# A change to a kernel

A Trainium2 kernel in raw Bass for eight cores. Each change is traced through the code before it is run; then its result is given, and at the end why.

## The inputs

From the reference program:

~~~python
D_MODEL = 1024
BATCH = 2
SEQ = 8192
DEPTH = 1
GRID_W = 64
HEAD_DIM = 64
A_Q_HEADS = 8
A_KV_HEADS = 2
A_GROUP = A_Q_HEADS // A_KV_HEADS
A_WIDTH = A_Q_HEADS * HEAD_DIM
B_HEADS = 4
B_V_DIM = 2 * HEAD_DIM
B_WIDTH = B_HEADS * B_V_DIM
ROPE_THETA = 10000.0
AXIAL_THETA = 10000.0
Q_BLOCK = 128
NORM_EPS = 1e-6
D_FF = -(-8 * D_MODEL // (3 * 256)) * 256
SPLIT_SIZES = (
    A_Q_HEADS * HEAD_DIM,
    A_KV_HEADS * HEAD_DIM,
    A_KV_HEADS * HEAD_DIM,
    B_HEADS * 2 * HEAD_DIM,
    B_HEADS * 2 * HEAD_DIM,
    B_HEADS * B_V_DIM,
    D_MODEL,
    D_MODEL,
)
IN_WIDTH = sum(SPLIT_SIZES)
def setup_inputs(seed: int = 0) -> dict:
    key = jax.random.key(seed)
    ks = jax.random.split(key, 20)
    def nrm(k, shape, scale):
        return jax.random.normal(k, shape, jnp.float32) * scale
    def gain(k, shape):
        return 1.0 + 0.02 * jax.random.normal(k, shape, jnp.float32)
    return {
        "x": nrm(ks[0], (BATCH, SEQ, D_MODEL), 1.0),
        "norm_mix": gain(ks[1], (DEPTH, D_MODEL)),
        "w_in": nrm(ks[2], (DEPTH, D_MODEL, IN_WIDTH), D_MODEL ** -0.5),
        "q_norm_a": gain(ks[3], (DEPTH, HEAD_DIM)),
        "k_norm_a": gain(ks[4], (DEPTH, HEAD_DIM)),
        "lambda_q1": nrm(ks[5], (DEPTH, HEAD_DIM), 0.1),
        "lambda_k1": nrm(ks[6], (DEPTH, HEAD_DIM), 0.1),
        "lambda_q2": nrm(ks[7], (DEPTH, HEAD_DIM), 0.1),
        "lambda_k2": nrm(ks[8], (DEPTH, HEAD_DIM), 0.1),
        "subln_b": gain(ks[9], (DEPTH, B_V_DIM)),
        "w_proj_a": nrm(ks[10], (DEPTH, A_WIDTH, D_MODEL), A_WIDTH ** -0.5),
        "w_proj_b": nrm(ks[11], (DEPTH, B_WIDTH, D_MODEL), B_WIDTH ** -0.5),
        "w_out": nrm(ks[12], (DEPTH, D_MODEL, D_MODEL), D_MODEL ** -0.5),
        "norm_ffn": gain(ks[13], (DEPTH, D_MODEL)),
        "w_gate_ffn": nrm(ks[14], (DEPTH, D_MODEL, D_FF), D_MODEL ** -0.5),
        "w_up_ffn": nrm(ks[15], (DEPTH, D_MODEL, D_FF), D_MODEL ** -0.5),
        "w_down_ffn": nrm(ks[16], (DEPTH, D_FF, D_MODEL), D_FF ** -0.5),
        "norm_final": gain(ks[17], (D_MODEL,)),
    }
~~~

## The kernel

This version passes the check below. Parts that the changes do not touch are left out, as marked.

~~~python
import math
from collections import namedtuple
from contextlib import ExitStack
import numpy as np
import concourse.bass as bass
import concourse.mybir as mybir
from concourse.bass_utils import run_bass_kernel_spmd
F32 = mybir.dt.float32
BF16 = mybir.dt.bfloat16
AF = mybir.ActivationFunctionType
ALU = mybir.AluOpType
AX = mybir.AxisListType
S = 8192
D = 1024
# ... lines 15 to 18 left out
NVEC = 3 * 1024 + 2 * 64 + 256
SBUF_FIRST = 16512
SBUF_END = 229368
NT = S // 128
NQ = NOWN // 128
# ... lines 24 to 27 left out
def bc_mid(ap2d, h):
    (ps, pn), (s, n) = ap2d.ap
    return bass.AP(ap2d.tensor, ap2d.offset, [[ps, pn], [0, h], [s, n]])
def bc_last(ap2d, n):
    (ps, pn), (s, h) = ap2d.ap
    return bass.AP(ap2d.tensor, ap2d.offset, [[ps, pn], [s, h], [0, n]])
def bc_heads(ap3d, h):
    (ps, pn), (s0, n0), (s1, n1) = ap3d.ap
    return bass.AP(ap3d.tensor, ap3d.offset, [[ps, pn], [s0, n0], [0, h], [s1, n1]])
def heads(ap, h):
    return ap.rearrange("p (h d) -> p h d", h=h)
def wview(w, p=128):
    return w.ap().rearrange("(c p) n -> p c n", p=p)
# ... lines 41 to 53 left out
def Sems(nc, es, prefix, names):
    return namedtuple("Sems", names)(*[es.enter_context(nc.semaphore(prefix + n)) for n in names.split()])
def build_program():
    nc = bass.Bass("TRN2", target_bir_lowering=False)
    def din(name, shape, dt=F32):
        return nc.dram_tensor(name, shape, dt, kind="ExternalInput")
    x_all = din("x_all", [S, D])
    tab_all = din("tab_all", [S, 256])
    w_kv = din("w_kv", [D, 1280])
    w_q = din("w_q", [D, 1024])
    w_g = din("w_g", [D, 2048])
# ... lines 65 to 70 left out
    vecs = din("vecs", [1, NVEC])
    subln_col = din("subln_col", [128, 1])
    ident_in = din("ident", [128, 128])
    out = nc.dram_tensor("out", [NOWN, D], F32, kind="ExternalOutput")
    kT_scr = nc.dram_tensor("kT_scr", [128, 5 * S], BF16, kind="Internal")
    vA_scr = nc.dram_tensor("vA_scr", [128, 64 * 130], BF16, kind="Internal")
    vB_scr = nc.dram_tensor("vB_scr", [128, 64 * 512], BF16, kind="Internal")
    g_scr = nc.dram_tensor("g_scr", [NOWN, 2048], BF16, kind="Internal")
    r_scr = nc.dram_tensor("r_scr", [16, 1024], F32, kind="Internal")
    x2_scr = nc.dram_tensor("x2_scr", [NOWN, D], F32, kind="Internal")
    with ExitStack() as es:
        es.enter_context(nc.allow_low_precision("bf16 matmul operands, fp32 accumulation"))
        PS = [es.enter_context(nc.psum_tensor(f"ps{i}", [128, 1024], F32)) for i in range(4)]
        m = SbufMap(nc, SBUF_FIRST)
        vec_b = m.put("vec_b", [128, NVEC], F32)
        ident_f = m.put("ident_f", [128, 128], F32)
        ident = m.put("ident_b", [128, 128], BF16)
# ... lines 88 to 90 left out
        cst = m.put("cst", [128, 16], F32)
        lam_w = m.put("lam_w", [128, 128], F32)
        U1 = m.put("U1", [128, 8, NOWN], BF16)
        U2 = m.put("U2", [128, 12 * NOWN], BF16)
        stage_off = m.off
        gmix_b = vec_b[:, 0:1024]
        gffn_b = vec_b[:, 1024:2048]
        gfin_b = vec_b[:, 2048:3072]
        gq_b = vec_b[:, 3072:3136]
        gk_b = vec_b[:, 3136:3200]
        neglam_col = cst[:, 4:5]
        gcol = cst[:, 5:6]
        eps_col = eps_t[:, 0:1]
        qT_all = U1
        h2T = U1
        oaT = U2[0:64, 0:8 * NOWN].rearrange("p (h n) -> p h n", h=8)
        obT = U2[:, 8 * NOWN:12 * NOWN].rearrange("p (h n) -> p h n", h=4)
        aT = U2[:, 0:22 * 1024].rearrange("p (k n) -> p k n", k=22)
# ... lines 109 to 129 stand in the diff
            dve.tensor_scalar(out=cst[:, 4:5], in0=cst[:, 4:5], scalar1=-LAMBDA_INIT, scalar2=None, op0=ALU.add)
            dve.tensor_scalar(out=cst[:, 5:6], in0=cst[:, 5:6], scalar1=1.0 - LAMBDA_INIT, scalar2=None, op0=ALU.mult).then_inc(c.dve, 1)
        def const_act(act):
            act.wait_ge(c.dve, 2)
            act.activation(out=cst[:, 2:4], in_=cst[:, 0:2], func=AF.Exp).then_inc(c.act, 1)
        NG = NT // 4
        m = SbufMap(nc, stage_off)
        k_xt = m.many(5, "xt", [128, D], F32)
        k_junk = m.put("xjunk", [128, D], BF16)
        k_xg = m.many(3, "xg", [128, D], BF16)
        k_xT = m.many(3, "xT", [128, 8, 128], BF16)
        assert m.off - stage_off >= 16384 + 16640
        k_tab = m.many(3, "tab", [128, 4, 256], F32)
        k_t1 = m.put("t1", [128, 512], F32)
        k_t2 = m.put("t2", [128, 512], F32)
        zA_off = m.off
        k_zA = m.many(2, "zA", [128, 4, 128], F32)
        k_kg = m.put("kg", [128, 4, 128], F32)
# ... lines 148 to 154 left out
        k_rs = m.put("xrs", [128, 64], F32)
        k_postB = m.many(4, "kpostB", [128, 512], BF16)
        postA_off = m.off
        k_postA = m.many(2, "kpostA", [128, 4, 128], BF16)
        vstA = m.many(2, "vstA", [128, 4, 130], BF16)
        Wg = m.put("Wg", [128, 8, 2048], BF16)
        xT_own = U2[:, 0:16384].rearrange("p (t c n) -> p t c n", t=16, c=8)
        Wq = U2[:, 16384:24576].rearrange("p (c n) -> p c n", c=8)
        U1f = U1[:].rearrange("p c n -> p (c n)")
        Wkv = U1f[:, 0:10240].rearrange("p (c n) -> p c n", c=8)
        kst = [U1f[:, 10240:12800].rearrange("p (b n) -> p b n", b=5), U1f[:, 12800:15360].rearrange("p (b n) -> p b n", b=5)]
        vstB = m.many(2, "vstB", [128, 4, 512], BF16)
        kv_end = m.off
        kx = [es.enter_context(nc.semaphore(f"k_xin{i}")) for i in range(5)]
        kt = [es.enter_context(nc.semaphore(f"k_tab{i}")) for i in range(3)]
        kko = [es.enter_context(nc.semaphore(f"k_kout{i}")) for i in range(2)]
        kvo = [es.enter_context(nc.semaphore(f"k_vout{i}")) for i in range(2)]
        k = Sems(nc, es, "k_", "w wq wg ones ssq lnx rsx xg xT xTe z vB zA vA kg sqA hsum hln hrs t2 postB u2 usum postA kT kTe gx")
        KT_SEQ = []
# ... lines 174 to 188 stand in the diff
                    pool.wait_ge(kx[t % 5], 16 * (t // 5 + 1))
# ... lines 190 to 201 stand in the diff
                    pool.tensor_tensor(out=heads(k_kg[:].rearrange("p t c -> p (t c)"), 8), in0=heads(k_zA[g % 2][:].rearrange("p t c -> p (t c)"), 8),
                                       in1=bc_mid(gk_b, 8), op=ALU.mult).then_inc(k.kg, 1)
        def kv_load_tab(sp, g):
            if g >= 3:
                if g - 3 < NG:
                    sp.wait_ge(k.postB, 4 * (g - 2))
                    sp.wait_ge(k.u2, g - 2)
                else:
                    sp.wait_ge(q.postB, 4 * (g - 3 - NG + 1))
                    sp.wait_ge(q.tabx, g - 3 - NG + 1)
            r0 = (g % NG) * 512
            sp.dma_start(out=k_tab[g % 3][:], in_=tab_all.ap()[r0:r0 + 512, :].rearrange("(t p) c -> p t c", p=128)).then_inc(kt[g % 3], 16)
        def kv_store_kT(sp, g):
            sp.wait_ge(k.kTe, 1 + max(kt_place("A", g), kt_place("B", 2 * g + 1)))
            sp.dma_start(out=kT_scr.ap().rearrange("p (b n) -> p b n", b=5)[:, :, g * 512:(g + 1) * 512], in_=kst[g % 2]).then_inc(kko[g % 2], 16)
        def kv_sp(sp):
            for it in range(NT + 12):
                t = it
                if t < NT:
                    if t >= 5:
                        sp.wait_ge(k.xg, t - 4)
# ... lines 223 to 229 stand in the diff
                if it >= 12 and it % 4 == 0 and it // 4 - 3 < NG:
                    g = it // 4 - 3
                    sp.wait_ge(k.vA, 4 * (g + 1))
                    sp.dma_start(out=vA_scr.ap()[:, g * 520:(g + 1) * 520], in_=vstA[g % 2][:].rearrange("p t c -> p (t c)")).then_inc(kvo[g % 2], 16)
                    sp.wait_ge(k.vB, 4 * (g + 1))
                    sp.dma_start(out=vB_scr.ap()[:, g * 2048:(g + 1) * 2048], in_=vstB[g % 2][:].rearrange("p t c -> p (t c)")).then_inc(kvo[g % 2], 16)
                    if g < NG - 1:
                        kv_store_kT(sp, g)
        def kv_z(t):
            zs = t % 2
            return PS[2 * zs][:, 0:512], PS[2 * zs][:, 512:1024], PS[2 * zs + 1][:, 0:256]
        def kv_pe_T(pe, t):
            pe.wait_ge(k.xg, t + 1)
            if t >= 1:
                pe.wait_ge(k.xTe, t)
            for cc in range(8):
                ins = pe.transpose(pT_ap[:, cc * 128:(cc + 1) * 128], k_xg[t % 3][:, cc * 128:(cc + 1) * 128], ident[:])
            ins.then_inc(k.xT, 1)
        def kv_pe_kT(pe, e):
            _, kind, n = KT_SEQ[e]
            if kind == "B":
                pe.wait_ge(k.postB, 2 * n + 2)
            else:
                pe.wait_ge(k.postA, n + 1)
            if e >= 1:
                pe.wait_ge(k.kTe, e)
            if kind == "B":
                for b in range(4):
                    for j in range(2):
                        o = (2 * b + j) * 128
                        ins = pe.transpose(pKT_ap[:, o:o + 128], k_postB[(2 * n + j) % 4][:, b * 128:(b + 1) * 128], ident[:])
            else:
                for j in range(4):
# ... lines 263 to 271 stand in the diff
                    kv_pe_T(pe, t + 1)
                if t < NT:
                    zvB, zkB, zA = kv_z(t)
                    xT = kv_xT(t)
                    pe.wait_ge(k.xTe, t + 1)
                    if t >= 2:
                        pe.wait_ge(k.vB, t - 1)
                        pe.wait_ge(k.vA, t - 1)
                        pe.wait_ge(k.t2, t - 1)
                    for cc in range(8):
                        pe.matmul(zvB, lhsT=xT[:, cc, :], rhs=Wkv[:, cc, 0:512], start=(cc == 0), stop=(cc == 7))
                        pe.matmul(zkB, lhsT=xT[:, cc, :], rhs=Wkv[:, cc, 512:1024], start=(cc == 0), stop=(cc == 7))
                        ins = pe.matmul(zA, lhsT=xT[:, cc, :], rhs=Wkv[:, cc, 1024:1280], start=(cc == 0), stop=(cc == 7))
                    ins.then_inc(k.z, 1)
                if t >= NT:
                    continue
                for e in range(len(KT_SEQ)):
                    if KT_SEQ[e][0] == it:
                        kv_pe_kT(pe, e)
        def kv_pe_rest(pe, it):
            for e in range(len(KT_SEQ)):
                if KT_SEQ[e][0] == it:
                    kv_pe_kT(pe, e)
        def kv_act_xT(act, t):
# ... lines 296 to 298 left out
            act.activation(out=kv_xT(t)[:].rearrange("p c n -> p (c n)") if t >= NQ else kv_xT(t).rearrange("p c n -> p (c n)"),
                           in_=pT_ap, func=AF.Copy).then_inc(k.xTe, 1)
        def kv_act_ssq(act, t):
# ... lines 302 to 305 left out
            if t % 4 == 3:
# ... lines 307 to 311 left out
                act.activation(out=k_ln[:], in_=k_ss[:, four], func=AF.Ln, scale=1.0 / D, bias=eps_col).then_inc(k.lnx, 1)
                act.wait_ge(k.lnx, g + 1)
                act.activation(out=k_rs[:, four], in_=k_ln[:], func=AF.Exp, scale=-0.5).then_inc(k.rsx, 1)
        def kv_act_kT(act, e):
            _, kind, n = KT_SEQ[e]
            g = n // 2 if kind == "B" else n
            act.wait_ge(k.kT, e + 1)
            if g >= 2 and not (kind == "B" and n % 2 == 1):
                act.wait_ge(kko[g % 2], 16 * (g // 2))
            if kind == "B":
                c0 = (n % 2) * 256
                act.activation(out=kst[g % 2][:, 1:5, c0:c0 + 256], in_=pKT_ap.rearrange("p (b n) -> p b n", b=4), func=AF.Copy).then_inc(k.kTe, 1)
            else:
                act.activation(out=kst[g % 2][:, 0, :], in_=pKT_ap[:, 0:512], func=AF.Copy).then_inc(k.kTe, 1)
        def kv_act_norm(act, g):
            act.wait_ge(k.zA, 4 * (g + 1))
            if g >= 1:
                act.wait_ge(k.hsum, g)
            act.activation(out=k_sqA[:], in_=k_zA[g % 2][:].rearrange("p t c -> p (t c)"), func=AF.Square).then_inc(k.sqA, 1)
        def kv_act_hrs(act, g):
            act.wait_ge(k.hsum, g + 1)
            if g >= 1:
                act.wait_ge(k.hrs, g)
            act.activation(out=k_hs[:, 8:16], in_=k_hs[:, 0:8], func=AF.Ln, scale=1.0 / 64, bias=eps_col).then_inc(k.hln, 1)
            act.wait_ge(k.hln, g + 1)
            if g >= 1:
# ... lines 338 to 344 stand in the diff
            for it in range(NT + 8):
                if it + 1 < NT:
                    kv_act_xT(act, it + 1)
                t = it - 1
                if 0 <= t < NT:
                    g = t // 4
                    act.wait_ge(k.z, t + 1)
                    if t % 4 == 0 and g >= 2:
                        act.wait_ge(kvo[g % 2], 32 * (g // 2))
                    act.activation(out=vstB[g % 2][:, t % 4, :], in_=kv_z(t)[0], func=AF.Copy, scale=k_rs[:, t:t + 1]).then_inc(k.vB, 1)
                if it >= 5 and it % 4 == 1 and (it - 5) // 4 < NG:
                    kv_act_norm(act, (it - 5) // 4)
                for e in range(len(KT_SEQ)):
                    if KT_SEQ[e][0] == it - 1 and it - 1 < NT:
                        kv_act_kT(act, e)
                if it >= 6 and it % 4 == 2 and (it - 6) // 4 < NG:
# ... lines 361 to 372 stand in the diff
                    rs = k_rs[:, t:t + 1]
                    tab = k_tab[g % 3]
                    dve.wait_ge(k.z, t + 1)
                    dve.wait_ge(k.rsx, g + 1)
                    if j == 0 and g >= 2:
                        dve.wait_ge(kvo[g % 2], 32 * (g // 2))
                        dve.wait_ge(k.kg, g - 1)
                        dve.wait_ge(k.sqA, g - 1)
                    dve.tensor_scalar(out=k_zA[g % 2][:, j, :], in0=zA[:, 0:128], scalar1=rs, scalar2=None, op0=ALU.mult).then_inc(k.zA, 1)
                    dve.tensor_scalar(out=heads(vstA[g % 2][:, j, :], 2)[:, :, 0:64], in0=heads(zA[:, 128:256], 2), scalar1=rs, scalar2=None,
                                      op0=ALU.mult).then_inc(k.vA, 1)
                    if j == 0:
                        dve.wait_ge(kt[g % 3], 16 * (g // 3 + 1))
                    if t >= 1:
                        dve.wait_ge(k.postB, t)
                    z3, t13, t23 = heads(zkB, 8), heads(k_t1[:], 8), heads(k_t2[:], 8)
                    tc, ts = tab[:, j, 128:192], tab[:, j, 192:256]
# ... lines 390 to 394 left out
                    if t >= 4:
                        dve.wait_ge(k.kT, kt_place("B", (t - 4) // 2) + 1)
                    dve.tensor_tensor(out=k_postB[t % 4][:], in0=k_t1[:], in1=k_t2[:], op=ALU.add).then_inc(k.postB, 1)
                if it >= 5 and it % 4 == 1 and (it - 5) // 4 < NG:
# ... lines 399 to 418 left out
                if it >= 6 and it % 4 == 2 and (it - 6) // 4 < NG:
                    g = (it - 6) // 4
                    dve.wait_ge(k.usum, g + 1)
                    dve.wait_ge(k.hrs, g + 1)
                    if g >= 2:
                        dve.wait_ge(k.kT, kt_place("A", g - 2) + 1)
                    dve.tensor_tensor(out=heads(k_postA[g % 2][:].rearrange("p t c -> p (t c)"), 8), in0=heads(k_u1[:], 8),
                                      in1=bc_last(k_hs[:, 16:24], 64), op=ALU.mult).then_inc(k.postA, 1)
        q_uq = SbufMap(nc, zA_off).put("uq", [128, 4, 512], F32)
        q_tabx = SbufMap(nc, u2_off).put("tabx", [128, 4, 128], F32)
        q_postA = SbufMap(nc, postA_off).put("qpostA", [128, 4, 512], BF16)
        m = SbufMap(nc, kv_end)
        q_hs = m.put("q_hs", [128, 96], F32)
        q_postB = k_postB
        q_sq = k_sqA
        gst = vstB
        gx = m.put("gx", [128, 128], F32)
# ... lines 436 to 459 stand in the diff
            pool.wait_ge(k.gx, 1)
            pool.wait_ge(k.usum, NG)
            for g in range(NQ // 4):
                pool.wait_ge(kt[(NG + g) % 3], 16 * ((NG + g) // 3 + 1))
                if g >= 1:
                    pool.wait_ge(q.tA, 4 * g)
# ... lines 466 to 477 stand in the diff
        def qg_pe_qT(pe, e):
            _, kind, n = QT_SEQ[e]
            if kind == "B":
                pe.wait_ge(q.postB, 2 * n + 2)
            else:
                pe.wait_ge(q.postA, n // 2 + 1)
            if e >= 1:
                pe.wait_ge(q.qTe, e)
            for b in range(4):
                for j in range(2):
                    o = (2 * b + j) * 128
                    src = q_postB[(2 * n + j) % 4][:, b * 128:(b + 1) * 128] if kind == "B" else q_postA[:, (2 * n + j) % 4, b * 128:(b + 1) * 128]
# ... lines 490 to 496 stand in the diff
                    Z, xT = q_Z[it % 2], xT_own[:, it]
                    if it < 2:
                        pe.wait_ge(k.vB, NT)
                        pe.wait_ge(k.t2, NT)
                    else:
                        pe.wait_ge(q.sq, it - 1)
                        pe.wait_ge(q.tA, it - 1)
                        pe.wait_ge(q.tB, it - 1)
                    for cc in range(8):
                        pe.matmul(Z[:, 0:512], lhsT=xT[:, cc, :], rhs=Wq[:, cc, 0:512], start=(cc == 0), stop=(cc == 7))
                        ins = pe.matmul(Z[:, 512:1024], lhsT=xT[:, cc, :], rhs=Wq[:, cc, 512:1024], start=(cc == 0), stop=(cc == 7))
                    ins.then_inc(q.z, 1)
                if it < 8:
# ... lines 510 to 525 stand in the diff
            if qq == 0:
                if t < 2:
# ... lines 528 to 534 stand in the diff
            act.wait_ge(q.qT, e + 1)
            if e == 0:
                act.wait_ge(k.z, NT)
                act.wait_ge(kko[0], 16 * (NG // 2))
                act.wait_ge(kko[1], 16 * (NG // 2))
            act.activation(out=qT_all[:, b0:b0 + 4, n * 256:(n + 1) * 256], in_=pKT_ap.rearrange("p (b n) -> p b n", b=4), func=AF.Copy).then_inc(q.qTe, 1)
        def qg_act(act):
            gate = 0
            for it in range(NQ + 4):
                if it < NQ:
                    act.wait_ge(q.z, it + 1)
                    if it == 0:
                        act.wait_ge(k.hsum, NG)
                    else:
                        act.wait_ge(q.hsum, it)
                    act.activation(out=q_sq[:], in_=q_Z[it % 2][:, 0:512], func=AF.Square, scale=k_rs[:, it:it + 1]).then_inc(q.sq, 1)
                if it < 8:
                    for e in range(len(KT_SEQ)):
                        if KT_SEQ[e][0] == NT + it:
                            kv_act_kT(act, e)
                if it >= 4 and it % 4 == 0:
                    g = it // 4 - 1
                    act.wait_ge(q.hsum, 4 * (g + 1))
                    if g >= 1:
                        act.wait_ge(q.postA, g)
# ... lines 560 to 576 stand in the diff
            for it in range(NQ + 1):
                if it < NQ:
                    g, j = it // 4, it % 4
                    Z = q_Z[it % 2]
                    rs = k_rs[:, it:it + 1]
                    tab = k_tab[(NG + g) % 3]
                    dve.wait_ge(q.sq, it + 1)
                    if j == 0 and g >= 1:
                        dve.wait_ge(q.hln, g)
                    dve.tensor_reduce(out=q_hs[:, 8 * j:8 * j + 8], in_=heads(q_sq[:], 8), axis=AX.X, op=ALU.add).then_inc(q.hsum, 1)
                    t13, t23 = heads(k_t1[:], 8), heads(k_t2[:], 8)
                    z3 = heads(Z[:, 512:1024], 8)
                    tc, ts = tab[:, j, 128:192], tab[:, j, 192:256]
                    if j == 0:
                        dve.wait_ge(kt[(NG + g) % 3], 16 * ((NG + g) // 3 + 1))
                    if it == 0:
                        dve.wait_ge(k.postB, NT)
                    else:
# ... lines 595 to 600 left out
                    if it < 4:
                        dve.wait_ge(k.kT, kt_place("B", NT // 2 - 2 + it // 2) + 1)
                    else:
                        dve.wait_ge(q.qT, qt_place("B", (it - 4) // 2) + 1)
# ... lines 605 to 618 left out
                if it % 4 == 3:
# ... lines 620 to 622 left out
                    if g >= 1:
                        dve.wait_ge(q.qT, qt_place("A", 2 * g - 1) + 1)
                    else:
                        dve.wait_ge(k.kT, len(KT_SEQ))
                        dve.wait_ge(kvo[0], 32 * (NG // 2))
                        dve.wait_ge(kvo[1], 32 * (NG // 2))
                    dve.tensor_tensor(out=heads(q_postA[:].rearrange("p t c -> p (t c)"), 32), in0=heads(q_uq[:].rearrange("p t c -> p (t c)"), 32),
                                      in1=bc_last(q_hs[:, 64:96], 64), op=ALU.mult).then_inc(q.postA, 1)
        def after_kv(e):
            e.wait_ge(kvo[0], 32 * (NG // 2))
            e.wait_ge(kvo[1], 32 * (NG // 2))
            e.wait_ge(kko[0], 16 * (NG // 2))
            e.wait_ge(kko[1], 16 * (NG // 2))
        def after_qg(e):
            after_kv(e)
            e.wait_ge(q.qTe, len(QT_SEQ))
            e.wait_ge(q.g, 4 * NQ)
            e.wait_ge(q.gst, 4 * NQ)
# ... lines 641 to 646 left out
        for i in range(2):
            kTs.append(m.put(f"kTs{i}", [128, S], BF16))
            Vs.append(m.put(f"Vs{i}", [128, 64 * 130], BF16))
# ... lines 650 to 657 left out
        accL = m.many(2, "accL", [128, 512], F32)
        sel_f = m.put("sel_f", [128, 128], F32)
        Sb = [PS[0], PS[1]]
        O_lo, O_hi = PS[2], PS[3]
        O_ap = PS[2]
        L0_ap, LB_ap = PS[3][:, 0:512], PS[3][:, 512:1024]
        slot_of = {0: 0, 1: 0, 2: 0, 3: 0, 4: 1, 5: 0, 6: 1, 7: 0}
        loads_of = {0: 1, 1: 1, 2: 1, 3: 1, 4: 1, 5: 2, 6: 2, 7: 3}
        akv = [es.enter_context(nc.semaphore(f"a_kv{i}")) for i in range(2)]
        a = Sems(nc, es, "a_", "s p pv lb acc sel oc oev lev rl rout rb oaT L0 L1 lnl r ddx dds dsq ss lnv rsf obT")
        AT_L1, AT_R, AT_DD, AT_SS, AT_RS, AT_OB = 3, 5, 9, 15, 17, 20
        def at_load(sp, u):
            sl = slot_of[u]
            if u < 4:
                sp.dma_start(out=kTs[sl][:], in_=kT_scr.ap()[:, 0:S]).then_inc(akv[sl], 16)
                sp.dma_start(out=Vs[sl][:], in_=vA_scr.ap()).then_inc(akv[sl], 16)
            else:
                sp.dma_start(out=kTs[sl][:], in_=kT_scr.ap()[:, (u - 3) * S:(u - 2) * S]).then_inc(akv[sl], 16)
# ... lines 676 to 684 stand in the diff
                sp.wait_ge(a.rl, ch + 1)
                sp.dma_start(out=r_scr.ap()[ch:ch + 1, :], in_=l_f[64:65, :]).then_inc(a.rout, 16)
                sp.wait_ge(a.rout, 16 * (ch + 1))
                if ch >= 1:
                    sp.wait_ge(a.oaT, ch)
                sp.dma_start(out=dd[0:64, :], in_=bass.AP(r_scr, ch * 1024, [[0, 64], [1, 1024]])).then_inc(a.rb, 16)
            for u in (5, 6, 7):
                done = 3 if u == 5 else u - 2 if u == 6 else 5
                sp.wait_ge(a.pv, (done + 1) * 256)
                at_load(sp, u)
        def at_pe_scores(pe, g):
            u, qc, t = g // 256, (g // 64) % 4, g % 64
            sl = slot_of[u]
            Sg = Sb[g % 2]
            if g % 256 == 0:
                pe.wait_ge(akv[sl], 32 * loads_of[u])
            if g >= 2:
# ... lines 702 to 757 left out
        def at_act_recip(act, n):
# ... lines 759 to 764 left out
            act.activation(out=l_f[:], in_=PS[3][:], func=AF.Ln).then_inc(a.lnl, 1)
            act.wait_ge(a.lnl, n + 1)
            act.activation(out=l_f[:], in_=l_f[:], func=AF.Exp, scale=-1.0).then_inc(a.r, 1)
        def at_act_rs(act, n):
# ... lines 769 to 771 left out
            act.activation(out=lnv[:], in_=L0_ap, func=AF.Ln, scale=1.0 / 128, bias=eps_col).then_inc(a.lnv, 1)
# ... lines 773 to 775 left out
            act.activation(out=rs_f[:], in_=lnv[:], func=AF.Exp, scale=-0.5).then_inc(a.rsf, 1)
        def at_act(act):
            after_qg(act)
            for g in range(NSTEP):
# ... lines 780 to 786 left out
                act.activation(out=p_sb[g % NPB][:], in_=Sb[g % 2][:], func=AF.Exp, scale=0.125).then_inc(a.p, 1)
# ... lines 788 to 883 left out
        mx = [es.enter_context(nc.semaphore(f"m_xin{i}")) for i in range(NP3)]
        mg = [es.enter_context(nc.semaphore(f"m_gin{i}")) for i in range(NP3)]
        mo = [es.enter_context(nc.semaphore(f"m_out{i}")) for i in range(2)]
        p = Sems(nc, es, "m_", "wpa wpb wout ya yb tab ysum yT ypT xo x2 ssq lnx rsx h2 h2tr h2T")
        def mix_pool(pool):
            after_at(pool)
            pool.dma_start(out=Wpa[:], in_=wview(w_pa, 64)).then_inc(p.wpa, 16)
            pool.dma_start(out=Wpb[:], in_=wview(w_pb)).then_inc(p.wpb, 16)
            pool.dma_start(out=Wout[:], in_=wview(w_out)).then_inc(p.wout, 16)
# ... lines 893 to 908 left out
        def mix_pe(pe):
            after_at(pe)
            YA, YB, XO = PS[0], PS[1], PS[2]
            for s_ in range(NQ + 4):
# ... lines 913 to 943 left out
                if 0 <= t < NQ:
# ... lines 945 to 947 left out
                    for cc in range(8):
                        ins = pe.transpose(pT3_ap[:, cc * 128:(cc + 1) * 128], m_yb[t % 2][:, cc * 128:(cc + 1) * 128], ident[:])
                    ins.then_inc(p.yT, 1)
                t = s_ - 4
                if 0 <= t < NQ:
# ... lines 953 to 955 left out
                    for cc in range(8):
                        ins = pe.transpose(pKT_ap[:, cc * 128:(cc + 1) * 128], m_h2[t % 2][:, cc * 128:(cc + 1) * 128], ident[:])
                    ins.then_inc(p.h2tr, 1)
        def mix_act(act):
            after_at(act)
            for s_ in range(NQ + 4):
                t = s_ - 3
                if 0 <= t < NQ:
# ... lines 964 to 971 left out
                    act.activation(out=st[:, 1:2], in_=st[:, 0:1], func=AF.Ln, scale=1.0 / D, bias=eps_col).then_inc(p.lnx, 1)
                    act.wait_ge(p.lnx, t + 1)
                    act.activation(out=st[:, 2:3], in_=st[:, 1:2], func=AF.Exp, scale=-0.5).then_inc(p.rsx, 1)
# ... lines 975 to 984 left out
        def mix_dve(dve):
            after_at(dve)
            YA, YB, XO = PS[0], PS[1], PS[2]
# ... lines 988 to 1031 left out
        fx = [es.enter_context(nc.semaphore(f"f_xin{i}")) for i in range(2)]
        fo = [es.enter_context(nc.semaphore(f"f_out{i}")) for i in range(2)]
        fg = [es.enter_context(nc.semaphore(f"f_wg{i}")) for i in range(2)]
        f = Sems(nc, es, "f_", "wd gu e a y x3 ssq lnx rsx o")
        NIDX = 12
        WIDTH = [512, 512, 512, 512, 512, 256]
        def ff_pairs(idx):
            return 44 * (idx // 6) + 8 * (idx % 6)
        def ff_pool(pool):
            after_mix(pool)
            for idx in range(NIDX):
                i, sc = idx % 2, idx % 6
                w, c0 = WIDTH[sc], sc * 512
                if idx >= 2:
                    pool.wait_ge(f.gu, ff_pairs(idx - 1))
                pool.dma_start(out=Wgs[i][:, :, 0:w], in_=wview(w_gate)[:, :, c0:c0 + w]).then_inc(fg[i], 16)
                pool.dma_start(out=Wus[i][:, :, 0:w], in_=wview(w_up)[:, :, c0:c0 + w]).then_inc(fg[i], 16)
                if idx == 0:
                    pool.dma_start(out=Wd[:], in_=wview(w_down)).then_inc(f.wd, 16)
# ... lines 1051 to 1066 left out
        def ff_pe(pe):
            after_mix(pe)
            n = 0
            for idx in range(NIDX):
                grp, sc, i = idx // 6, idx % 6, idx % 2
                pe.wait_ge(fg[i], 32 * (idx // 2 + 1))
                for kk in range(WIDTH[sc] // 128):
                    cols = slice(kk * 128, (kk + 1) * 128)
                    for hf in range(2):
                        GU = PS[n % 2]
# ... lines 1077 to 1085 left out
                if sc == 5:
                    for tt in range(8):
                        t = grp * 8 + tt
                        Y = PS[2 + t % 2]
# ... lines 1090 to 1100 left out
        def ff_act(act):
            after_mix(act)
            n = 0
            for grp in range(2):
                for _ in range(44):
# ... lines 1106 to 1108 left out
                    act.activation(out=f_e[n % 2][:], in_=PS[n % 2][:, 0:512], func=AF.Silu).then_inc(f.e, 1)
                    n += 1
                for tt in range(8):
# ... lines 1112 to 1118 left out
                    act.activation(out=f_st[:, 1:2], in_=f_st[:, 0:1], func=AF.Ln, scale=1.0 / D, bias=eps_col).then_inc(f.lnx, 1)
                    act.wait_ge(f.lnx, t + 1)
                    act.activation(out=f_st[:, 2:3], in_=f_st[:, 1:2], func=AF.Exp, scale=-0.5).then_inc(f.rsx, 1)
        def ff_dve(dve):
            after_mix(dve)
            n = 0
            for grp in range(2):
                for j in range(44):
                    kk, hf = j // 2, j % 2
                    dve.wait_ge(f.e, n + 1)
                    if grp == 1 and j == 0:
                        dve.wait_ge(f.y, 8)
                    dve.tensor_tensor(out=aT[:, kk, hf * 512:(hf + 1) * 512], in0=f_e[n % 2][:], in1=PS[n % 2][:, 512:1024], op=ALU.mult).then_inc(f.a, 1)
                    n += 1
                for tt in range(8):
                    t = grp * 8 + tt
                    i = t % 2
                    dve.wait_ge(f.y, t + 1)
                    dve.wait_ge(fx[i], 16 * (t // 2 + 1))
                    if t >= 1:
                        dve.wait_ge(f.o, t)
                    dve.tensor_tensor(out=f_x3[:], in0=PS[2 + t % 2][:], in1=f_x2[i][:], op=ALU.add).then_inc(f.x3, 1)
                    dve.wait_ge(f.rsx, t + 1)
                    if t >= 2:
# ... lines 1143 to 1149 stand in the diff
        mix_sp(sp)
        ff_sp(sp)
        kv_pool(pool)
        qg_pool(pool)
        mix_pool(pool)
        ff_pool(pool)
        kv_pe(pe)
        qg_pe(pe)
# ... lines 1158 to 1164 stand in the diff
        mix_act(act)
        ff_act(act)
        const_dve(dve)
        kv_dve(dve)
        qg_dve(dve)
        at_dve(dve)
        mix_dve(dve)
        ff_dve(dve)
    return nc
_NC_CACHE = {}
def _rope_tab(ang):
    c, s = np.cos(ang), np.sin(ang)
    return np.concatenate([c, c], axis=1), np.concatenate([-s, s], axis=1)
def _host_inputs(inputs):
    f = lambda a: np.ascontiguousarray(np.asarray(a, dtype=np.float32))
    x = f(inputs["x"])
    w_in = f(inputs["w_in"])[0]
    w_kv = np.concatenate([w_in[:, 1792:2304], w_in[:, 1280:1792], w_in[:, 512:640], w_in[:, 640:768]], axis=1)
    order = [0, 4, 1, 5, 2, 6, 3, 7]
    aq = np.concatenate([w_in[:, h * 64:(h + 1) * 64] for h in order], axis=1)
    w_q = np.concatenate([aq, w_in[:, 768:1280]], axis=1)
    w_g = w_in[:, 2304:4352]
    vecs = np.concatenate([f(inputs["norm_mix"])[0], f(inputs["norm_ffn"])[0], f(inputs["norm_final"]),
# ... lines 1188 to 1199 left out
    common = {
        "w_kv": np.ascontiguousarray(w_kv), "w_q": np.ascontiguousarray(w_q), "w_g": np.ascontiguousarray(w_g),
        "w_pa": f(inputs["w_proj_a"])[0], "w_pb": f(inputs["w_proj_b"])[0], "w_out": f(inputs["w_out"])[0],
        "w_gate": f(inputs["w_gate_ffn"])[0], "w_up": f(inputs["w_up_ffn"])[0], "w_down": f(inputs["w_down_ffn"])[0],
        "vecs": np.ascontiguousarray(vecs), "subln_col": np.ascontiguousarray(f(inputs["subln_b"])[0][:, None]),
        "ident": np.eye(128, dtype=np.float32),
    }
    in_maps = []
    for c in range(8):
# ... lines 1209 to 1213 left out
        in_maps.append(m)
# ... lines 1215 to 1226 left out
~~~

## The check

Each version is built for the chip and then run in the instruction-level simulator with its race detector on. The run must end, and the outputs must be finite and agree with the reference within bounds. A version can fail by a data race, a semaphore race, a deadlock, NaN or inf, wrong values, a read of memory that it has not written, or a refusal by the build. The simulator fills memory that was never written with NaN and refuses most reads of bytes that still belong to an earlier tile.

## Change 1, to the kernel above

~~~diff
--- before.py
+++ after.py
@@ -109,21 +109,26 @@
         pT_ap = PS[1][:, 512:1024].bitcast(BF16)
         pKT_ap = PS[3][:, 512:1024].bitcast(BF16)
         pT3_ap = PS[3][:, 0:512].bitcast(BF16)
-        c = Sems(nc, es, "c_", "loaded dve act")
+        c = Sems(nc, es, "c_", "idin gmix loaded ident dve act")
         def const_sp(sp):
-            sp.dma_start(out=vec_b[:], in_=bass.AP(vecs, 0, [[0, 128], [1, NVEC]])).then_inc(c.loaded, 16)
-            sp.dma_start(out=ident_f[:], in_=ident_in.ap()).then_inc(c.loaded, 16)
+            sp.dma_start(out=ident_f[:], in_=ident_in.ap()).then_inc(c.idin, 16)
+            sp.dma_start(out=vec_b[:, 0:1024], in_=bass.AP(vecs, 0, [[0, 128], [1, 1024]])).then_inc(c.gmix, 16)
+        def const_rest_sp(sp):
+            sp.dma_start(out=vec_b[:, 1024:NVEC], in_=bass.AP(vecs, 1024, [[0, 128], [1, NVEC - 1024]])).then_inc(c.loaded, 16)
             sp.dma_start(out=cst[:, 5:6], in_=subln_col.ap()).then_inc(c.loaded, 16)
         def const_dve(dve):
             dve.memset(ones_f[:], 1.0)
             dve.memset(ones_b[:], 1.0)
             dve.memset(eps_t[:], EPS)
-            dve.wait_ge(c.loaded, 48)
-            dve.tensor_copy(ident[:], ident_f[:])
+            dve.wait_ge(c.idin, 16)
+            dve.tensor_copy(ident[:], ident_f[:]).then_inc(c.ident, 1)
+        def const_lam_dve(dve):
+            dve.wait_ge(c.loaded, 32)
             dve.tensor_tensor(out=lam_w[:, 0:64], in0=vec_b[:, 3200:3264], in1=vec_b[:, 3264:3328], op=ALU.mult)
             dve.tensor_tensor(out=lam_w[:, 64:128], in0=vec_b[:, 3328:3392], in1=vec_b[:, 3392:3456], op=ALU.mult).then_inc(c.dve, 1)
             dve.wait_ge(c.dve, 1)
             dve.tensor_reduce(out=cst[:, 0:2], in_=lam_w[:].rearrange("p (a n) -> p a n", a=2), axis=AX.X, op=ALU.add).then_inc(c.dve, 1)
+        def const_lam2_dve(dve):
             dve.wait_ge(c.act, 1)
             dve.tensor_tensor(out=cst[:, 4:5], in0=cst[:, 3:4], in1=cst[:, 2:3], op=ALU.subtract).then_inc(c.dve, 1)
             dve.wait_ge(c.dve, 3)
@@ -174,15 +179,18 @@
         for it in range(NT + 8):
             if it % 2 == 1 and 0 <= (it - 3) // 2 < NT // 2 and it >= 3:
                 KT_SEQ.append((it, "B", (it - 3) // 2))
-            if it % 4 == 0 and it >= 8 and (it - 8) // 4 < NG:
+            if it % 4 == 0 and it >= 8 and (it - 8) // 4 < NG - 1:
                 KT_SEQ.append((it, "A", (it - 8) // 4))
+            if it == NT + 2:
+                KT_SEQ.append((it, "A", NG - 1))
         def kt_place(kind, n):
             return [x[1:] for x in KT_SEQ].index((kind, n))
         def kv_xT(t):
             return xT_own[:, t] if t < NQ else k_xT[t % 3]
         def kv_pool(pool):
-            pool.dma_start(out=Wkv, in_=wview(w_kv)).then_inc(k.w, 16)
-            pool.wait_ge(c.loaded, 48)
+            for c0, c1 in ((0, 512), (512, 1024), (1024, 1280)):
+                pool.dma_start(out=Wkv[:, :, c0:c1], in_=wview(w_kv)[:, :, c0:c1]).then_inc(k.w, 16)
+            pool.wait_ge(c.gmix, 16)
             for it in range(NT + 5):
                 t = it
                 if t < NT:
@@ -190,12 +198,14 @@
                     if t >= 3:
                         pool.wait_ge(k.xT, t - 2)
                     pool.tensor_tensor(out=k_xg[t % 3][:], in0=k_xt[t % 5][:], in1=gmix_b, op=ALU.mult).then_inc(k.xg, 1)
-                if it == 8:
-                    pool.dma_start(out=Wq, in_=wview(w_q)).then_inc(k.wq, 16)
-                if it == 16:
-                    pool.dma_start(out=Wg[:], in_=wview(w_g)).then_inc(k.wg, 16)
+                if 10 <= it < 18:
+                    pool.dma_start(out=Wq[:, it - 10, :], in_=wview(w_q)[:, it - 10, :]).then_inc(k.wq, 16)
+                if 20 <= it < 60 and it % 5 == 0:
+                    pool.dma_start(out=Wg[:, it // 5 - 4, :], in_=wview(w_g)[:, it // 5 - 4, :]).then_inc(k.wg, 16)
                 if it >= 8 and it % 4 == 0:
                     g = it // 4 - 2
+                    if g == 0:
+                        pool.wait_ge(c.loaded, 32)
                     pool.wait_ge(k.zA, 4 * (g + 1))
                     if g >= 1:
                         pool.wait_ge(k.u2, g)
@@ -223,7 +233,12 @@
                         sp.wait_ge(k.ssq, t - 4)
                     sp.dma_start(out=k_xt[t % 5][:], in_=x_all.ap()[t * 128:(t + 1) * 128, :]).then_inc(kx[t % 5], 16)
                 if it == 0:
+                    const_sp(sp)
+                if it == 3:
+                    sp.wait_ge(k.w, 48)
                     kv_load_tab(sp, 0)
+                    const_rest_sp(sp)
+                if it == 7:
                     kv_load_tab(sp, 1)
                 if it >= 12 and it % 4 == 0:
                     kv_load_tab(sp, it // 4 - 1)
@@ -263,9 +278,9 @@
                     ins = pe.transpose(pKT_ap[:, j * 128:(j + 1) * 128], k_postA[n % 2][:, j, :], ident[:])
             ins.then_inc(k.kT, 1)
         def kv_pe(pe):
-            pe.wait_ge(c.dve, 1)
+            pe.wait_ge(c.ident, 1)
             kv_pe_T(pe, 0)
-            pe.wait_ge(k.w, 16)
+            pe.wait_ge(k.w, 48)
             for it in range(NT + 8):
                 t = it
                 if t + 1 < NT:
@@ -338,7 +353,7 @@
                 act.wait_ge(k.postA, g)
             act.activation(out=k_hs[:, 16:24], in_=k_hs[:, 8:16], func=AF.Exp, scale=-0.5).then_inc(k.hrs, 1)
         def kv_act(act):
-            act.wait_ge(c.dve, 1)
+            act.wait_ge(c.ident, 1)
             for t in range(4):
                 kv_act_ssq(act, t)
             kv_act_xT(act, 0)
@@ -361,12 +376,16 @@
                     kv_act_hrs(act, (it - 6) // 4)
                 if it + 4 < NT:
                     kv_act_ssq(act, it + 4)
+                if it == 10:
+                    const_act(act)
         def kv_dve(dve):
             dve.memset(vstA[0][:], 1.0)
             dve.memset(vstA[1][:], 1.0).then_inc(k.ones, 1)
             dve.wait_ge(k.ones, 1)
             for it in range(NT + 8):
                 t = it - 1
+                if it == 9:
+                    const_lam_dve(dve)
                 if 0 <= t < NT:
                     g, j = t // 4, t % 4
                     _, zkB, zA = kv_z(t)
@@ -436,24 +455,31 @@
         qout = [es.enter_context(nc.semaphore(f"q_gout{i}")) for i in range(2)]
         q = Sems(nc, es, "q_", "z g gst sq hsum hln hrs tabx tB postB tA usum postA qT qTe")
         q_Z = [PS[0], PS[2]]
-        q_G = [PS[1][:, 0:512], PS[3][:, 0:512]]
-        QG_AFTER = [3 * (j + 1) for j in range(NQ)]
+        q_G = [PS[1][:, 0:512], PS[3][:, 0:512], PS[1][:, 512:1024]]
+        QG_AFTER = [3 * (j + 1) for j in range(NQ)] + [52, 56, 60, 64]
         QT_SEQ = []
         for it in range(NQ + 4):
-            if it % 2 == 1 and it >= 3 and (it - 3) // 2 < NQ // 2:
-                QT_SEQ.append((it, "B", (it - 3) // 2))
-            if it % 4 == 2 and it >= 6 and (it - 6) // 4 < NQ // 4:
-                QT_SEQ.append((it, "A", 2 * ((it - 6) // 4)))
-                QT_SEQ.append((it, "A", 2 * ((it - 6) // 4) + 1))
+            if it % 2 == 0 and 6 <= it <= NQ:
+                QT_SEQ.append((it, "B", it // 2 - 1))
+            if it in (4, 5):
+                QT_SEQ.append((it, "B", it - 4))
+            if it % 2 == 1 and 5 <= it <= NQ + 1:
+                QT_SEQ.append((it, "A", (it - 5) // 2))
+            if it == NQ + 2:
+                QT_SEQ.append((it, "A", 7))
         def qt_place(kind, n):
             return [x[1:] for x in QT_SEQ].index((kind, n))
         def qg_sp(sp):
             kv_load_tab(sp, NG + 2)
             for n2 in range(NQ):
-                if n2 == 4:
+                if n2 == 1:
                     kv_store_kT(sp, NG - 1)
                 if n2 == 6:
                     kv_load_tab(sp, NG + 3)
+                if n2 == 8:
+                    after_kv(sp)
+                    sp.wait_ge(k.z, NT)
+                    at_load(sp, 0)
                 sp.wait_ge(q.gst, 4 * (n2 + 1))
                 sp.dma_start(out=g_scr.ap()[n2 * 128:(n2 + 1) * 128, :], in_=gst[n2 % 2][:].rearrange("p t c -> p (t c)")).then_inc(qout[n2 % 2], 16)
         def qg_pool(pool):
@@ -466,12 +492,14 @@
                 pool.tensor_tensor(out=q_tabx[:], in0=k_tab[(NG + g) % 3][:, :, 0:128], in1=bc_mid(gx[:], 4), op=ALU.mult).then_inc(q.tabx, 1)
         def qg_pe_gate(pe, n):
             t, qq = n // 4, n % 4
-            G = q_G[n % 2]
+            G = q_G[n % 3]
             if n == 0:
-                pe.wait_ge(k.wg, 16)
+                pe.wait_ge(k.wg, 128)
                 pe.wait_ge(k.vA, NT)
-            if n >= 2:
-                pe.wait_ge(q.gst, n - 1)
+            if n == 2:
+                pe.wait_ge(k.xTe, NT)
+            if n >= 3:
+                pe.wait_ge(q.gst, n - 2)
             for cc in range(8):
                 ins = pe.matmul(G, lhsT=xT_own[:, t, cc, :], rhs=Wg[:, cc, qq * 512:(qq + 1) * 512], start=(cc == 0), stop=(cc == 7))
             ins.then_inc(q.g, 1)
@@ -490,7 +518,7 @@
                     ins = pe.transpose(pKT_ap[:, o:o + 128], src, ident[:])
             ins.then_inc(q.qT, 1)
         def qg_pe(pe):
-            pe.wait_ge(k.wq, 16)
+            pe.wait_ge(k.wq, 128)
             gate = 0
             for it in range(NQ + 4):
                 if it < NQ:
@@ -510,16 +538,13 @@
                     kv_pe_rest(pe, NT + it)
                     if it == 7:
                         pe.wait_ge(k.kTe, len(KT_SEQ))
-                upto = QG_AFTER[it] if it < NQ else 48 + 4 * (it - NQ + 1)
-                while gate < upto:
+                qg_pe_gate(pe, gate)
+                for e in range(len(QT_SEQ)):
+                    if QT_SEQ[e][0] == it:
+                        qg_pe_qT(pe, e)
+                for gate in range(gate + 1, QG_AFTER[it]):
                     qg_pe_gate(pe, gate)
-                    gate += 1
-                for e in range(len(QT_SEQ)):
-                    if QT_SEQ[e][0] == it - 2:
-                        qg_pe_qT(pe, e)
-            for e in range(len(QT_SEQ)):
-                if QT_SEQ[e][0] > NQ + 1:
-                    qg_pe_qT(pe, e)
+                gate = QG_AFTER[it]
         def qg_act_gate(act, n):
             t, qq = n // 4, n % 4
             act.wait_ge(q.g, n + 1)
@@ -528,7 +553,7 @@
                     act.wait_ge(kvo[t], 32 * (NG // 2))
                 else:
                     act.wait_ge(qout[t % 2], 16 * (t // 2))
-            act.activation(out=gst[t % 2][:, qq, :], in_=q_G[n % 2], func=AF.Sigmoid, scale=k_rs[:, t:t + 1]).then_inc(q.gst, 1)
+            act.activation(out=gst[t % 2][:, qq, :], in_=q_G[n % 3], func=AF.Sigmoid, scale=k_rs[:, t:t + 1]).then_inc(q.gst, 1)
         def qg_act_qT(act, e):
             _, kind, n = QT_SEQ[e]
             b0 = 4 if kind == "B" else 0
@@ -560,17 +585,15 @@
                     act.activation(out=q_hs[:, 32:64], in_=q_hs[:, 0:32], func=AF.Ln, scale=1.0 / 64, bias=eps_col).then_inc(q.hln, 1)
                     act.wait_ge(q.hln, g + 1)
                     act.activation(out=q_hs[:, 64:96], in_=q_hs[:, 32:64], func=AF.Exp, scale=-0.5).then_inc(q.hrs, 1)
-                upto = QG_AFTER[it] if it < NQ else 48 + 4 * (it - NQ + 1)
-                while gate < upto:
+                qg_act_gate(act, gate)
+                for e in range(len(QT_SEQ)):
+                    if QT_SEQ[e][0] == it:
+                        qg_act_qT(act, e)
+                for gate in range(gate + 1, QG_AFTER[it]):
                     qg_act_gate(act, gate)
-                    gate += 1
-                for e in range(len(QT_SEQ)):
-                    if QT_SEQ[e][0] == it - 2:
-                        qg_act_qT(act, e)
-            for e in range(len(QT_SEQ)):
-                if QT_SEQ[e][0] > NQ + 1:
-                    qg_act_qT(act, e)
+                gate = QG_AFTER[it]
         def qg_dve(dve):
+            const_lam2_dve(dve)
             dve.tensor_copy(gx[:, 0:64], gq_b)
             dve.tensor_copy(gx[:, 64:96], vec_b[:, 3104:3136])
             dve.tensor_copy(gx[:, 96:128], vec_b[:, 3072:3104]).then_inc(k.gx, 1)
@@ -676,9 +699,6 @@
                 sp.dma_start(out=Vs[sl][:, 0:64 * 128].rearrange("p (t c) -> p t c", c=128),
                              in_=vB_scr.ap().rearrange("p (t c) -> p t c", c=512)[:, :, (u - 4) * 128:(u - 3) * 128]).then_inc(akv[sl], 16)
         def at_sp(sp):
-            after_kv(sp)
-            sp.wait_ge(k.z, NT)
-            at_load(sp, 0)
             after_qg(sp)
             at_load(sp, 4)
             for ch in range(16):
@@ -1143,7 +1163,6 @@
                         dve.wait_ge(fo[i], 16 * (t // 2))
                     dve.scalar_tensor_tensor(out=f_o[i][:], in0=f_x3[:], scalar=f_st[:, 2:3], in1=gfin_b, op0=ALU.mult, op1=ALU.mult).then_inc(f.o, 1)
         sp, pool, pe, act, dve = nc.sync, nc.gpsimd, nc.tensor, nc.scalar, nc.vector
-        const_sp(sp)
         kv_sp(sp)
         qg_sp(sp)
         at_sp(sp)
@@ -1158,7 +1177,6 @@
         at_pe(pe)
         mix_pe(pe)
         ff_pe(pe)
-        const_act(act)
         kv_act(act)
         qg_act(act)
         at_act(act)
~~~

### Trace

1. The hunks.
 - Constants: `c.loaded` (48) is split into `c.idin`, `c.gmix`, `c.loaded` (32) and `c.ident`. The lambda work becomes `const_lam_dve` and `const_lam2_dve`.
 - `KT_SEQ`: A15 moves from trip 68 to 66.
 - Pool: `Wkv` in 3 DMAs, `Wq` in 8, `Wg` in 8, with `k.w` 48, `k.wq` 128, `k.wg` 128.
 - SP: constants and table loads are spread over trips 0, 3 and 7.
 - PE and ACT start on `c.ident`. `const_act` moves to ACT trip 10, `const_lam_dve` to DVE trip 9.
 - qg: gates get a third bank, `PS[1][:, 512:1024]`. `QT_SEQ` is rebuilt. `kv_store_kT(sp, NG - 1)` moves to n2 = 1, `at_load(sp, 0)` to n2 = 8. `const_lam2_dve` opens `qg_dve`.

2. Do the counts match the increments? `c.loaded` takes two DMAs of 16 (the rest of `vec_b`, and `cst[:, 5:6]`), and both readers wait for 32. `k.w` takes 3 x 16 and is waited at 48 only. `Wq` runs for it = 10..17, indices 0..7, total 128. `Wg` runs for it = 20, 25, ..., 55, `it // 5 - 4` = 0..7, total 128. Every wait is for the full total, so no partial count stands for a particular DMA. The fp32 to bf16 cast stays on gpsimd, which the Trainium skill's DMA page requires. Partition stays dim 0 in each slice.

3. Who writes each constant before it is read? Pool reads `gmix_b` (columns 0..1023) after `c.gmix`. `gk_b` lies in the late part; its printed first use, at Pool it = 8, is preceded by `pool.wait_ge(c.loaded, 32)`. `ident` and `eps_t` come from DVE: the memsets precede the copy that increments `c.ident`, and DVE is strict FIFO. `gq_b` is read in `qg_dve`, after DVE's own `c.loaded` wait. If an omitted line waited for 48 it would hang, but none is printed.

4. Can the start deadlock? Pool issues three DMAs with no wait, so `k.w` reaches 48 alone. SP at trip 0 issues xt[0], ident, gmix; trip 3 waits for 48, then loads table 0 and the rest. Trip 7 needs `k.xg` 3 and `k.ssq` 3. Pool's xg(0..2) have no `k.xT` wait, and ACT does four ssq first. DVE wants table 1 at t = 4, whose load depends on nothing DVE produces there. No cycle.

5. The lambda chain: DVE trip 9 sets `c.dve` to 2; ACT trip 10 waits for 2. DVE up to trip 8 needs z(7), kT B1 (PE trip 5, evicted by ACT trip 6) and hrs 0 (ACT trip 6), all before ACT's block. `const_lam2_dve` waits `c.act`, then raises 3 and waits for it. The final cst writes precede every q.postB on DVE, so a wait for all `q.qTe` follows them. `after_qg` contains that wait.

6. KT tail: the places end 63 B30, 64 A14, 65 B31, 66 A15. `kv_pe` stops at 63; qg trips 0, 1, 2 issue the rest, and ACT does the same trips. A15 needs `k.postA` 16. DVE issues it inside `kv_dve` at 66, ACT hrs 15 at 66, Pool kg 15 at 68, all in the kv part. DVE's postA 15 waits for kT A13, at 60. No qg instruction is needed first.

7. The new `QT_SEQ`: 4 B0; 5 B1, A0; 6 B2; 7 A1; 8 B3; 9 A2; 10 B4; 11 A3; 12 B5; 13 A4; 14 B6; 15 A5; 16 B7; 17 A6; 18 A7. That is sixteen entries, each once, all below trip 20. `QG_AFTER` has 20 entries ending at 64; trip 0 issues gates 0, 1, 2, trip 19 gates 60..63. PE and ACT use the same order.

8. Suspicion: B0 writes `pKT_ap` at trip 4, while the wait `pe.wait_ge(k.kTe, len(KT_SEQ))` only stands at trip 7, and e = 0 has no `q.qTe` wait. Does ACT still read A15 there? PE issues gate 12 just before B0, which waits `q.gst` >= 10. ACT increments the tenth gst (gate 9) at its trip 3; its A15 copy is at trip 2, ahead of gates 6..8. ScalarE is strict FIFO, so the tenth gst follows that read. The order holds even though the explicit wait comes too late.

9. Gate banks: gate n reuses the bank of n - 3 and waits `q.gst` n - 2, which is that gate's own eviction. First uses: n = 0 and 1 are covered by `k.vA` NT (the zA read is earlier on DVE). n = 2 uses `pT_ap`'s bank and waits `k.xTe` NT. Z uses PS[0] and PS[2], transposes the upper bank of PS[3], so the active banks are distinct.

10. qg cycles, by hand.
 - Trip 4: z(4) needs sq, tA, tB at 3. ACT sq(4) and hrs 0 follow, which free DVE's postA 0 at DVE trip 3. B0 needs postB 2, from DVE trip 1. ACT's B0 copy waits both kko for 128, so the last store is needed. SP issues it at n2 = 1 after gst 4 and kTe from ACT trip 2. Gate 12's qout wait needs SP's n2 = 1 store, needing gst 8 from trip 2.
 - Trip 5: A0 needs postA 1, freed as above.
 - Middle: DVE postA 1 waits for A1, place 4, PE trip 7, and for ACT's trip 8, whose z(8) precedes B3. A2 at 9 then finds postA 2. DVE postA 2 waits for A3, place 8, PE trip 11, which needs only postA 2.
 - Last: postA 3 waits A5 (PE 15) and ACT hrs at 16; A6 and A7 at 17 and 18 follow. B7 at 16 needs postB 16, from DVE trip 15. DVE's tA lines are omitted; the printed counts show no cycle.

11. Reuse in q_postB: DVE trip 8 waits for B2's place (3) + 1 = 4, the reader of slots 0 and 1. q_postA waits A(2g - 1), the last reader of a group. qT writes U1 only after `k.z` NT and both kko, so Wkv and kst are dead.

12. `at_load(sp, 0)` at n2 = 8 writes 16384 + 16640 = 33024 bytes. The offset line is omitted; the assert reserves that size at `stage_off`, over xt, junk, xg and xT (34816 bytes). `after_kv` and `k.z` NT close reads of xT and xg. xt's and junk's last uses by ACT precede the gst 32 already waited by SP. No printed qg buffer lies there: uq starts at `zA_off`, and q_hs and gx at `kv_end`. Its DRAM sources are complete by kvo and kko. The call resolves, since `qg_sp` runs after `at_load` is defined; slot 0's order on `akv` is unchanged.

13. Weighing: no fault was found on the printed lines. The riskiest new access is B0's transpose into `pKT_ap` at trip 4; it is closed by `pe.wait_ge(q.gst, n - 2)` in gate 12. The omitted lines leave a small remainder. The forecast is a pass.

Verdict before the run: it passes the check (chance of passing: 85 in 100).

### Result

The version passed the check. It also gave the right result on a Trainium2 chip.

## Why change 1 passed

A near version deadlocked:

~~~text
DeadlockException: Deadlock detected!
simulate(): machine quiescent with 5 timeline(s) still parked — deadlock:
  Core 0: ACT waits for SP, SP waits for ACT.
  Core 0: ACT is stuck at I-24671 (EventSemaphore, just before kernel.py:563): k_kout1 (Sem115) is 112 and must be >= 128. SP I-497 (DMACopy, kernel.py:224) would add 16, but comes 7 instructions after I-490, where SP is stuck.
  Core 0: SP is stuck at I-490 (EventSemaphore, just before kernel.py:482): q_gst (Sem149) is 7 and must be >= 8. ACT I-24674 (Activation, kernel.py:554) would add 1, but comes 3 instructions after I-24671, where ACT is stuck; 56 more instructions would add to it.
[cut]
~~~

From that version to this one:

~~~diff
--- before.py
+++ after.py
@@ -180,6 +180,8 @@
             if it % 2 == 1 and 0 <= (it - 3) // 2 < NT // 2 and it >= 3:
                 KT_SEQ.append((it, "B", (it - 3) // 2))
-            if it % 4 == 0 and it >= 8 and (it - 8) // 4 < NG:
+            if it % 4 == 0 and it >= 8 and (it - 8) // 4 < NG - 1:
                 KT_SEQ.append((it, "A", (it - 8) // 4))
+            if it == NT + 2:
+                KT_SEQ.append((it, "A", NG - 1))
         def kt_place(kind, n):
             return [x[1:] for x in KT_SEQ].index((kind, n))
@@ -458,12 +460,12 @@
         QT_SEQ = []
         for it in range(NQ + 4):
-            if it % 2 == 0 and 2 <= it <= NQ:
+            if it % 2 == 0 and 6 <= it <= NQ:
                 QT_SEQ.append((it, "B", it // 2 - 1))
-            if it % 4 == 1 and it >= 5:
+            if it in (4, 5):
+                QT_SEQ.append((it, "B", it - 4))
+            if it % 2 == 1 and 5 <= it <= NQ + 1:
                 QT_SEQ.append((it, "A", (it - 5) // 2))
-            if it % 4 == 3 and it >= 7 or it == NQ + 2:
-                QT_SEQ.append((it, "A", (it - 5) // 2))
-        QT_SEQ = [x for x in QT_SEQ if x != (NQ + 3, "A", 7)]
-        QT_SEQ = [(it, kind, 7 if it == NQ + 2 else n) for it, kind, n in QT_SEQ]
+            if it == NQ + 2:
+                QT_SEQ.append((it, "A", 7))
         def qt_place(kind, n):
             return [x[1:] for x in QT_SEQ].index((kind, n))
@@ -471,5 +473,5 @@
             kv_load_tab(sp, NG + 2)
             for n2 in range(NQ):
-                if n2 == 4:
+                if n2 == 1:
                     kv_store_kT(sp, NG - 1)
                 if n2 == 6:
~~~

The easiest place to break is ACT's wait before the first qT copy, `act.wait_ge(kko[1], 16 * (NG // 2))`, which is 128 and needs the last kT store. That store sits on SP's queue among waits for `q.gst`, which ACT raises.

In the near version B0 stood at trip 2 and the store at `n2 == 4`. ACT had done gates 0 to 6, so `q_gst` was 7, and blocked with `k_kout1` at 112, seven stores. SP blocked at `q_gst` >= 8, the wait of n2 = 1, before the store (I-497, seven instructions after I-490). Moving the store alone would not suffice: its `k.kTe` count needs A15's copy, then at ACT trip 4, after B0 (not run).

Here `if n2 == 1:` puts the store after `q.gst` 4, not 16, and its own wait for `k.kTe` 48. `if it == NT + 2:` gives that kTe at ACT trip 2, and `if it in (4, 5):` holds B0 until trip 4. Leaving the store at `n2 == 4` would need gst 16, while ACT has 13 there (not run). The early A15 copy also lets gate 12's `pe.wait_ge(q.gst, n - 2)`, 10, cover B0's write to `pKT_ap`.

The rule comes from the code and the message: a wait must not precede, on its queue, what its own increment depends on.

The trace in hindsight. Step 10 decided it: "SP issues it at n2 = 1 after gst 4 and kTe from ACT trip 2." Step 8 closed the PSUM side.

False: step 6, "the places end 63 B30, 64 A14, 65 B31, 66 A15". Those are trips. `KT_SEQ` has 48 entries, so the places are 44, 45, 46 and 47, and the store waits for 48. The conclusion stands.

Steps 10 and 12 rested partly on left-out lines, the DVE tA lines and the attention buffer offsets. The simulator run and the chip result settle both for the cases run.

To carry over. When entries move between software-pipelined trips, check each in-order queue for a wait whose increment comes from another queue that waits on a later instruction of the first, counting semaphore values at the moved trip.
